# A change to a kernel

A Trainium2 kernel in raw Bass. Each change is traced through the code before it is run; then its result is given, and at the end why.

## The inputs

From the reference program:

~~~python
D_MODEL = 1024
BATCH = 1
SEQ = 1024
DEPTH = 1
PLE_DIM = 256
N_HEADS = 16
N_KV_HEADS = 2
HEAD_DIM = 64
GROUP = N_HEADS // N_KV_HEADS
ATTN_WIDTH = N_HEADS * HEAD_DIM
KV_WIDTH = N_KV_HEADS * HEAD_DIM
CONV_WIDTH = D_MODEL
CONV_KERNEL = 31
WINDOW = 128
BLOCK = 128
ROPE_DIM = HEAD_DIM // 4
ROPE_THETA = 500000.0
N_BRANCH = 2
EPS = 1e-6
MAX_POS_OFFSET = 1024
COL_SIZES = (CONV_WIDTH, CONV_WIDTH, CONV_WIDTH,
             ATTN_WIDTH, KV_WIDTH, KV_WIDTH, ATTN_WIDTH,
             D_MODEL, D_MODEL)
IN_WIDTH = sum(COL_SIZES)
kernel_name = "hybrid_conformer_conv_swa_sink_gated_merge"
_drawn_inputs = setup_inputs
def setup_inputs(seed: int = 0) -> dict:
    key = jax.random.key(seed)
    ks = jax.random.split(key, 20)
    f32 = jnp.float32
    x = jax.random.normal(ks[0], (BATCH, SEQ, D_MODEL), f32)
    p = jax.random.normal(ks[1], (DEPTH, BATCH, SEQ, PLE_DIM), f32)
    offsets = jax.random.randint(ks[2], (BATCH, 1), 0, MAX_POS_OFFSET, dtype=jnp.int32)
    positions = offsets + jnp.arange(SEQ, dtype=jnp.int32)[None, :]
    w_in = jax.random.normal(ks[3], (DEPTH, D_MODEL, IN_WIDTH), f32) * D_MODEL ** -0.5
    ln_pre = 1.0 + 0.05 * jax.random.normal(ks[4], (DEPTH, D_MODEL), f32)
    ln_post = 1.0 + 0.05 * jax.random.normal(ks[5], (DEPTH, D_MODEL), f32)
    w_dw = jax.random.normal(ks[6], (DEPTH, CONV_KERNEL, CONV_WIDTH), f32) * CONV_KERNEL ** -0.5
    b_dw = 0.02 * jax.random.normal(ks[7], (DEPTH, CONV_WIDTH), f32)
    conv_ln_g = 1.0 + 0.05 * jax.random.normal(ks[8], (DEPTH, CONV_WIDTH), f32)
    conv_ln_b = 0.02 * jax.random.normal(ks[9], (DEPTH, CONV_WIDTH), f32)
    w_pw = jax.random.normal(ks[10], (DEPTH, CONV_WIDTH, CONV_WIDTH), f32) * CONV_WIDTH ** -0.5
    sinks = 0.5 * jax.random.normal(ks[11], (DEPTH, N_HEADS), f32)
    w_br_conv = jax.random.normal(ks[12], (DEPTH, CONV_WIDTH, D_MODEL), f32) * CONV_WIDTH ** -0.5
    w_br_attn = jax.random.normal(ks[13], (DEPTH, ATTN_WIDTH, D_MODEL), f32) * ATTN_WIDTH ** -0.5
    w_out = jax.random.normal(ks[14], (DEPTH, D_MODEL, D_MODEL), f32) * D_MODEL ** -0.5
    w_ple_gate = jax.random.normal(ks[15], (DEPTH, D_MODEL, D_MODEL), f32) * D_MODEL ** -0.5
    w_ple_proj = jax.random.normal(ks[16], (DEPTH, PLE_DIM, D_MODEL), f32) * PLE_DIM ** -0.5
    return {"x": x, "p": p, "positions": positions, "w_in": w_in, "ln_pre": ln_pre,
            "ln_post": ln_post, "w_dw": w_dw, "b_dw": b_dw, "conv_ln_g": conv_ln_g,
            "conv_ln_b": conv_ln_b, "w_pw": w_pw, "sinks": sinks, "w_br_conv": w_br_conv,
            "w_br_attn": w_br_attn, "w_out": w_out, "w_ple_gate": w_ple_gate,
            "w_ple_proj": w_ple_proj}
def setup_inputs(seed=0):
    import zlib
    import numpy as np
    out = dict(_drawn_inputs(seed))
    spreads = {}
    factors = {'conv_ln_b': 4.323, 'sinks': 8.0}
    for name, (base, spread) in spreads.items():
        noise = np.random.default_rng([zlib.crc32(name.encode()), seed]).standard_normal(out[name].shape)
        drawn = base * np.exp(spread * noise) if base else spread * noise
        out[name] = __import__('jax').numpy.asarray(drawn.astype(out[name].dtype))
    for name, factor in factors.items():
        out[name] = (out[name] * factor).astype(out[name].dtype)
    return out
~~~

## The kernel

This version passes the check below. Parts that the changes do not touch are left out, as marked.

~~~python
from contextlib import ExitStack
import concourse.bass as bass
from concourse import mybir
F32 = mybir.dt.float32
F32R = mybir.dt.float32r
I32 = mybir.dt.int32
U32 = mybir.dt.uint32
ALU = mybir.AluOpType
ACT = mybir.ActivationFunctionType
AX_X = mybir.AxisListType.X
P = 128
D = 1024
S = 1024
KT = D // P
HALF = 512
# ... lines 16 to 18 left out
HEADS = 16
NB = S // P
HD = 64
EPS = 1e-6
SCALE = HD ** -0.5
NEG = -3.0e38
# ... lines 25 to 29 left out
C0 = 42
D0 = 50
# ... lines 32 to 38 left out
PLE_STEPS = 2
# ... lines 40 to 44 left out
def build(nc, dram):
    with ExitStack() as ctx:
        def sem(name):
            return ctx.enter_context(nc.semaphore(name))
        KB = 1024
        start = (nc.sbuf_base + 31) // 32 * 32
        RA, RB, RC, RD, RE = (start + 32 * KB * j for j in range(5))
        W = start + 160 * KB
        G = W + 24 * KB
        def at(name, shape, dt, offset):
            return nc.alloc_sbuf_tensor_at(name, [P] + shape, dt, offset=offset)
        h_hi = at("h_hi", [KT, S], F32R, RA)
        h_lo = at("h_lo", [KT, S], F32R, RB)
        ple_out = at("ple_out", [KT, S], F32, RB)
        conv = at("conv", [KT, S], F32, RC)
        qo = at("qo", [KT, S], F32, RD)
        p_raw = at("p_raw", [PLE_KT, S], F32, RD)
        p_hi = at("p_hi", [PLE_KT, S], F32R, RD + 8 * KB)
        p_lo = at("p_lo", [PLE_KT, S], F32R, RD + 16 * KB)
        u_size = (4 * (PAD + S) + 31) // 32 * 32
        u = [at(f"u{j}", [PAD + S], F32, RD + 32 * KB - u_size * (2 - j)) for j in range(2)]
        kdup = at("kdup", [2, S], F32, RE)
        vkeys = at("vkeys", [NB, P], F32, RE + 8 * KB)
        cos_t = at("cos_t", [S], F32, RE + 12 * KB)
        sin_t = at("sin_t", [S], F32, RE + 16 * KB)
        rtmp = at("rtmp", [S], F32, RE + 20 * KB)
# ... lines 71 to 80 stand in the diff
        c_hi = at("c_hi", [KT, S], F32R, RB)
        c_lo = at("c_lo", [KT, S], F32R, RC)
        y_hi = at("y_hi", [KT, S], F32R, RE)
        y_lo = at("y_lo", [KT, S], F32R, RD)
        m_hi = at("m_hi", [KT, S], F32R, RB)
        m_lo = at("m_lo", [KT, S], F32R, RA)
        wout = at("wout", [KT, S], F32, RC)
        x1_hi = at("x1_hi", [KT, S], F32R, RE)
# ... lines 89 to 91 left out
        w_hi = at("w_hi", [2, KT * P], F32R, W + 8 * KB)
        w_lo = at("w_lo", [2, KT * P], F32R, W + 16 * KB)
        tanh_t = at("tanh_t", [S], F32, G)
        diag = at("diag", [NB, P], F32, G)
        diag_ln = at("diag_ln", [NB, P], F32, G + 4 * KB)
        tanh_h = at("tanh_h", [HALF], F32, G + 2 * KB)
        ring_h = at("ring_h", [2, 2, HALF], F32, G + 4 * KB)
# ... lines 99 to 105 stand in the diff
        upper = at("upper", [P], F32, G + 21 * KB)
        upper_q = at("upper_q", [P], F32, G + 21 * KB + 512)
        cols = at("cols", [NCOL], F32, G + 22 * KB)
        small = G + 22 * KB + 4 * ((NCOL + 7) // 8 * 8)
        names = {}
        for name, n in (("half_g", KT), ("half_b", KT), ("mean_sq", 8), ("rstd", 8), ("expo", 8), ("sinks", 16),
                        ("smax", 16), ("nmax", 16), ("esink", 16), ("denom", 16), ("rden", 16)):
# ... lines 113 to 115 left out
        sinks, smax, nmax, esink, denom, rden = (names[n] for n in ("sinks", "smax", "nmax", "esink", "denom", "rden"))
        assert small <= nc.sbuf_usable_end
        psg = ctx.enter_context(nc.psum_tensor("psg", [P, 2, S], F32))
        psb = ctx.enter_context(nc.psum_tensor("psb", [P, 4, HALF], F32))
# ... lines 120 to 125 left out
        w_lo_ready = sem("w_lo_ready")
        tile_done = sem("tile_done")
        ps_free = [sem("ps_free0"), sem("ps_free1")]
        spilled = [sem("spilled0"), sem("spilled1")]
        ple_spilled = [sem(f"ple_spilled{k}") for k in range(KT)]
        gate_loaded = [sem("gate_loaded0"), sem("gate_loaded1")]
        tanh_ready = sem("tanh_ready")
        gated = sem("gated")
        vec = sem("vec")
# ... lines 135 to 149 left out
        bcast_done = sem("bcast_done")
        full_ready = sem("full_ready")
        hi_ready = sem("hi_ready")
        lo_ready = sem("lo_ready")
        conv_done = sem("conv_done")
# ... lines 155 to 162 stand in the diff
        rope_done = sem("rope_done")
        k_dup = sem("k_dup")
        v_turned = sem("v_turned")
        v_ready = sem("v_ready")
        scores_done = sem("scores_done")
        cur_copied = sem("cur_copied")
        prev_used = sem("prev_used")
        max_ready = sem("max_ready")
# ... lines 171 to 177 stand in the diff
        ln_tanh = sem("ln_tanh")
        ln_full = sem("ln_full")
        out_ready = sem("out_ready")
        stored = sem("stored")
        XT, PT, WALL, COLS, CONST, POS, SINKS, OUT = (dram[n] for n in (
# ... lines 183 to 190 stand in the diff
            def __init__(self, eng, s):
                self.eng, self.s, self.base, self.n = eng, s, 0, 0
            def step(self, ins):
                ins.then_inc(self.s, 1)
                self.n += 1
            def wait(self):
                self.eng.wait_ge(self.s, self.base + self.n)
            def enter(self, i, per, first=0):
                self.before, self.per = self.base + self.n, per
                self.base, self.n = (i - first) * per + self.before, 0
            def leave(self, times):
                assert self.n == self.per, (self.n, self.per)
                self.base, self.n = self.before + self.per * times, 0
# ... lines 204 to 209 left out
        def _(sp):
            def load_weights(step, slot, need=None):
                if need is not None:
                    sp.wait_ge(w_lo_ready, need)
                sp.dma_start(w_raw[:, slot, :], WALL[:, step, :]).then_inc(w_loaded[slot], 16)
# ... lines 215 to 222 left out
            sp.dma_start(ident[:], CONST[:, 0, :]).then_inc(consts_loaded, 16)
            sp.dma_start(cols[:], COLS).then_inc(consts_loaded, 16)
            sp.dma_start(upper[:], CONST[:, 1, :]).then_inc(consts_loaded, 16)
            sp.dma_start(upper_q[:], CONST[:, 2, :]).then_inc(consts_loaded, 16)
            sp.dma_start(sinks[:], SINKS).then_inc(consts_loaded, 16)
# ... lines 228 to 242 left out
        def _(pe):
            def product(slot, rhs_hi, rhs_lo, ready=None, kts=KT, wslot=0, wk=0, halves=(0, 1), beside=None):
                for k in range(kts):
# ... lines 246 to 250 left out
                    for n, (w, r) in enumerate(passes):
                        for h in halves:
                            mm = nc.tensor.matmul(psg[:, slot, h * HALF:(h + 1) * HALF],
# ... lines 254 to 257 left out
            def first_pair():
                order = [(0, 0)] + [(slot, k - slot) for k in range(1, KT - 2) for slot in range(2)]
                order += [(0, KT - 2), (0, KT - 1)] + [(1, k) for k in range(KT - 3, KT)]
                for slot, k in order:
# ... lines 262 to 266 left out
                    for n, (w, r) in enumerate(((w_hi, h_hi), (w_lo, h_hi), (w_hi, h_lo))):
                        for h in range(2):
                            mm = nc.tensor.matmul(psg[:, slot, h * HALF:(h + 1) * HALF], w[:, slot, k * P:(k + 1) * P],
# ... lines 270 to 273 left out
            def tile(a2, j, rhs_hi, rhs_lo, ready=None, halves=(0, 1), beside=None):
                pe.wait_ge(w_lo_ready, a2 * 2 + (j + PLE_STEPS + 1))
                pe.wait_ge(ps_free[j], a2 + 4)
                product(j, rhs_hi, rhs_lo, ready, wslot=j, halves=halves, beside=beside)
# ... lines 278 to 291 left out
            def mean_square(ready, count, blocks=range(NB)):
                pe.wait_ge(ready, count)
                for c in blocks:
                    mm = nc.tensor.matmul(psb[:, 2, c:c + 1], sums[:, c * P:(c + 1) * P], ones[:, 0:1],
                                          start=True, stop=True)
                mm.then_inc(msq_done, 1)
            def broadcast(n, banks=(0, 1), source=diag):
                pe.wait_ge(diag_ready, n)
                dg = source[:].rearrange("p c q -> p (c q)")
                for h, bank in enumerate(banks):
                    mm = nc.tensor.matmul(psb[:, bank, :], ones[:], dg[:, h * HALF:(h + 1) * HALF], start=True, stop=True)
                mm.then_inc(bcast_done, 1)
# ... lines 304 to 306 left out
            for t in range(KT):
                if t % 4 == 0:
                    pe.wait_ge(w_lo_ready, t // 4 + 1)
                if t >= 2:
                    pe.wait_ge(ps_free[t % 2], t // 2)
                product(t % 2, p_hi, p_lo, kts=PLE_KT, wslot=t // 4, wk=(t % 4) * PLE_KT,
                        beside=p_tile_ready if t == 0 else None)
# ... lines 314 to 318 left out
            pairs(A0 + 2, Q0, h_hi, h_lo)
            def turn_values(k):
                if k != 1:
                    return
                pe.wait_ge(ps_free[1], 4 + V_TILE // 2 + 1)
                for c in range(NB):
                    mm = nc.tensor.transpose(psb[:, 2 + c // 4, (c % 4) * P:(c % 4 + 1) * P], v_t[:, c * P:(c + 1) * P], ident[:])
                mm.then_inc(v_turned, 1)
# ... lines 327 to 416 stand in the diff
            tile(D0 // 2 + 3, 1, h_hi, h_lo, beside=lambda k: broadcast(2, source=diag_ln) if k == 1 else None)
            pairs(E0, F0, o_hi, o_lo, KT)
            pairs(F0, G0, c_hi, c_lo, 2 * KT)
            pairs(G0, H0, y_hi, y_lo, 3 * KT)
# ... lines 421 to 428 left out
        def _(pool):
            own = Chain(pool, pool_own)
            nc.gpsimd.memset(ones[:], 1.0).then_inc(init_done, 1)
            own.step(nc.gpsimd.memset(expo[:], -0.5))
            def rsqrt(n, c=slice(0, NB)):
                pool.wait_ge(msq_ready, n)
                own.wait()
# ... lines 436 to 440 left out
            own.wait()
            nc.gpsimd.tensor_scalar(cos_t[:], cos_t[:], -2.0, 1.0, ALU.mult, ALU.add).then_inc(trig_ready, 1)
            nc.gpsimd.tensor_scalar(sin_t[:], sin_t[:], cols[:, COL_SGN:COL_SGN + 1], None, ALU.mult).then_inc(trig_ready, 1)
# ... lines 444 to 449 left out
        def _(act):
            def settled():
                act.nop(nofuse=True)
            def high(a2, j):
                act.wait_ge(w_loaded[j % 2], (a2 + j // 2) * 16 + 32)
                act.wait_ge(tile_done, a2 * 2 + (j + KT - 1))
                nc.scalar.activation(w_hi[:, j % 2, :], w_raw[:, j % 2, :], ACT.Copy).then_inc(w_hi_ready, 1)
            def product_done(a2, j):
                act.wait_ge(tile_done, a2 * 2 + (j + KT + 1))
            def read_out(a2, j):
                act.wait_ge(ps_free[j], a2 + 5)
# ... lines 461 to 463 left out
            def spill(dst, slot):
                act.dma_start(dst, ring[:, slot, :]).then_inc(spilled[slot], 16)
# ... lines 466 to 518 left out
            def glu_and_merge(i, first=False):
# ... lines 520 to 522 left out
                nc.scalar.activation(tanh_t[:], psg[:, 0, :], ACT.Tanh, scale=0.5).then_inc(ps_free[0], 1)
# ... lines 524 to 526 left out
                if not first:
                    act.wait_ge(spilled[0], i * 16)
                nc.scalar.activation(ring[:, 0, :], psg[:, 0, :], ACT.Tanh, scale=0.5).then_inc(ps_free[0], 1)
                act.wait_ge(ps_free[0], i * 2 + 6)
# ... lines 531 to 533 left out
                if not first:
                    act.wait_ge(spilled[1], i * 16)
                nc.scalar.activation(ring[:, 1, :], psg[:, 1, :], ACT.Tanh, scale=0.5).then_inc(ps_free[1], 1)
                act.wait_ge(ps_free[1], i * 2 + 6)
# ... lines 538 to 542 left out
            nc.scalar.activation(v_t[:], cos_t[:], ACT.Sin, scale=0.5).then_inc(sin_ready, 1)
# ... lines 544 to 546 left out
            nc.scalar.activation(k_raw[:], psg[:, 0, :], ACT.Copy).then_inc(qk_raw, 1)
            high(K_TILE // 2, 2)
            product_done(K_TILE // 2, 1)
            act.wait_ge(trig_ready, 1)
            nc.scalar.activation(v_t[:], psg[:, 1, :], ACT.Copy).then_inc(ps_free[1], 1)
            def query_pair(i, conv_over=False):
                for j in range(2):
                    high(i + Q0 // 2, j + 1)
                    product_done(i + Q0 // 2, j)
                    if conv_over:
                        act.wait_ge(conv_done, KT + 1)
                    settled()
                    nc.scalar.activation(qo[:, i * 2 + j, :], psg[:, j, :], ACT.Copy).then_inc(qk_raw, 1)
            query_pair(0)
            act.wait_ge(rope_done, 1)
            for g in range(2):
                for half in range(2):
                    act.dma_start(kdup[half * HD:(half + 1) * HD, g, :], k_raw[g * HD:(g + 1) * HD, :]).then_inc(k_dup, 16)
            act.wait_ge(v_turned, 1)
            nc.scalar.activation(vkeys[:].rearrange("p c d -> p (c d)"), psb[:, 2:4, :].rearrange("p b s -> p (b s)"),
# ... lines 567 to 642 stand in the diff
                act.wait_ge(centred, c + 1)
                if c >= 2:
                    act.wait_ge(var_summed, c)
                nc.scalar.activation(ring[:, c % 2, :], conv[:, c, :], ACT.Square).then_inc(sq_made, 1)
            for m in range(KT):
                a2, j = (D0 + m) // 2, m % 2
                product_done(a2, j)
                act.wait_ge(full_ready, m + KT)
                nc.scalar.activation(tanh_t[:], psg[:, j, :], ACT.Tanh, scale=0.5).then_inc(tanh_ready, 1)
                high(a2, j + 2)
                act.wait_ge(full_ready, m + (KT + 1))
                split_high(o_hi, m, qo[:, m, :], 0.5)
# ... lines 655 to 657 left out
            def load_gate(r, slot, a2):
                act.wait_ge(ps_free[slot], a2 + 4)
                act.dma_start(ring[:, slot, :], GATES[:, r, :]).then_inc(gate_loaded[slot], 16)
            def norm_tanh(k):
# ... lines 662 to 664 left out
                nc.scalar.activation((tanh_t, work)[k % 2][:], conv[:, k, :], ACT.Tanh, bias=half_b[:, k:k + 1],
                                     scale=half_g[:, k:k + 1]).then_inc(ln_tanh, 1)
# ... lines 667 to 670 left out
            for m in range(KT):
                a2, j = (E0 + m) // 2, m % 2
                load_gate(m, j, a2)
                if m == 0:
                    act.wait_ge(tile_done, E0 + KT)
# ... lines 676 to 705 left out
            def w_out_tile(a2, j, m, h):
                half = slice(h * HALF, (h + 1) * HALF)
# ... lines 708 to 713 left out
            def x1_high(h, k):
                half = slice(h * HALF, (h + 1) * HALF)
# ... lines 716 to 719 left out
            def gate_tile(a2, j, m, h, more=True, again=True):
                half = slice(h * HALF, (h + 1) * HALF)
# ... lines 722 to 747 left out
        def _(dve):
            own = Chain(dve, vec)
            stt = nc.vector.scalar_tensor_tensor
            def product_done(a2, j):
                dve.wait_ge(tile_done, a2 * 2 + (j + KT + 1))
            def low(step, slot):
                dve.wait_ge(w_hi_ready, step + 1)
                nc.vector.tensor_tensor(w_lo[:, slot, :], w_raw[:, slot, :], w_hi[:, slot, :].bitcast(F32),
                                        ALU.subtract).then_inc(w_lo_ready, 1)
            def tile_low(t):
                low(t + PLE_STEPS, t % 2)
# ... lines 759 to 828 left out
            def conv_steps():
                for i in range(KT):
# ... lines 831 to 847 left out
                    own.wait()
                    nc.vector.tensor_tensor(acc, acc, work[:], ALU.add).then_inc(conv_done, 1)
# ... lines 850 to 861 left out
            def rope(t, slot, count, free):
                dve.wait_ge(qk_raw, count)
                dve.wait_ge(trig_ready, 2)
                dve.nop(nofuse=True)
                nc.vector.stream_shuffle(rtmp[:], psg[:, slot, :], swap).then_inc(ps_free[slot], 1)
                dve.wait_ge(ps_free[slot], free)
                own.step(nc.vector.tensor_tensor(rtmp[:], rtmp[:], sin_t[:], ALU.mult))
                own.step(nc.vector.tensor_tensor(t, t, cos_t[:], ALU.mult))
                own.wait()
                nc.vector.tensor_tensor(t, t, rtmp[:], ALU.add).then_inc(rope_done, 1)
            tile_low(Q0)
            taps(4)
            rope(k_raw[:], 0, 1, K_TILE // 2 + 5)
            for j in range(KT):
                tile_low(Q0 + 1 + j)
                taps(5 if j < 4 else 40)
                dve.wait_ge(rope_done, j + 1)
# ... lines 879 to 946 stand in the diff
            def add_to_variance(c):
                dve.wait_ge(sq_made, c + 1)
                dve.wait_ge(var_summed, c + 1)
                nc.vector.tensor_tensor(sums[:], sums[:], ring[:, c % 2, :], ALU.add).then_inc(var_summed, 1)
            own.wait()
            for m in range(KT):
# ... lines 953 to 959 stand in the diff
                nc.vector.tensor_tensor(qo[:, m, :], qo[:, m, :], work[:], ALU.mult).then_inc(full_ready, 1)
                if m < KT // 2:
                    centre(2 * m)
                    centre(2 * m + 1)
                split_low(o_lo, o_hi, m, qo[:, m, :], m + (KT + 1), 0.5)
# ... lines 965 to 969 left out
            def norm_scale(k):
                dve.wait_ge(bcast_done, 2)
                nc.vector.tensor_tensor(conv[:, k, :], conv[:, k, :], banks01, ALU.mult).then_inc(ln_scaled, 1)
            def norm_finish(k):
                dve.wait_ge(ln_tanh, k + 1)
                own.step(nc.vector.tensor_scalar(conv[:, k, :], conv[:, k, :], col("ln_g", k), col("ln_b", k), ALU.mult, ALU.add))
                own.wait()
                stt(conv[:, k, :], (tanh_t, work)[k % 2][:], 1.0, conv[:, k, :], ALU.add, ALU.mult).then_inc(ln_full, 1)
# ... lines 978 to 982 left out
            for m in range(KT):
# ... lines 984 to 994 left out
                stt(merged[:, m, :], ring[:, j, :], 1.0, psg[:, j, :], ALU.add, ALU.mult).then_inc(ps_free[j], 1)
                tile_low(E0 + m + 2)
            c_low(KT - 1)
            with dve.Fori(0, KT // 2) as i:
                for j in range(2):
# ... lines 1000 to 1002 left out
                    nc.vector.tensor_tensor(work[:], psg[:, j, :], ring[:, j, :], ALU.mult).then_inc(ps_free[j], 1)
# ... lines 1004 to 1017 left out
            def add_square(a2, j, m, h):
                half = slice(h * HALF, (h + 1) * HALF)
# ... lines 1020 to 1022 left out
            def x1_full(h, k):
                half = slice(h * HALF, (h + 1) * HALF)
# ... lines 1025 to 1029 left out
            def x1_low(h, k):
                half = slice(h * HALF, (h + 1) * HALF)
# ... lines 1032 to 1039 left out
            def gate_tile(a2, j, m, h):
                half = slice(h * HALF, (h + 1) * HALF)
# ... lines 1042 to 1074 left out
def kernel(x, p, positions, w_in, ln_pre, ln_post, w_dw, b_dw, conv_ln_g, conv_ln_b,
           w_pw, sinks, w_br_conv, w_br_attn, w_out, w_ple_gate, w_ple_proj):
# ... lines 1077 to 1084 left out
    first = np.stack([glu, val, gconv, gattn], axis=2).reshape(P, 4 * KT, KT * P)
    ple = k_major(np.asarray(w_ple_proj)[0]).reshape(P, PLE_STEPS, KT * P)
    weights = np.concatenate([ple, first, k, v, q, cgate, agate] +
                             [k_major(np.asarray(w)[0]) for w in (w_br_attn, w_pw, w_br_conv, w_out, w_ple_gate)], axis=1)
    per_tile = lambda a: np.asarray(a)[0].reshape(KT, P).T
    taps = np.asarray(w_dw)[0].reshape(TAPS, KT, P).transpose(2, 1, 0).reshape(P, KT * TAPS)
    dim = np.arange(P) % HD
    inv = np.where(dim < 16, (500000.0 ** (-(dim % 8) / 8.0)), 0.0).astype(np.float32)
    sgn = np.where(dim < 8, -1.0, 1.0).astype(np.float32)
    cols = np.concatenate([per_tile(a) for a in (ln_pre, ln_post, conv_ln_g, conv_ln_b, b_dw)] +
# ... lines 1095 to 1101 stand in the diff
        "weights": weights, "cols": cols, "masks": masks,
        "positions": np.broadcast_to(np.asarray(positions), (P, S)),
        "sinks_b": np.broadcast_to(np.asarray(sinks)[0][order], (P, HEADS)),
    }
    arrays = {n: np.ascontiguousarray(a) for n, a in arrays.items()}
# ... lines 1107 to 1115 left out
~~~

## The check

Each version is built for the chip and then run in the instruction-level simulator with its race detector on. The run must end, and the outputs must be finite and agree with the reference within bounds. A version can fail by a data race, a semaphore race, a deadlock, NaN or inf, wrong values, a read of memory that it has not written, or a refusal by the build. The simulator fills memory that was never written with NaN and refuses most reads of bytes that still belong to an earlier tile.

## Change 1, to the kernel above

~~~diff
--- before.py
+++ after.py
@@ -71,10 +71,9 @@
         v_t = at("v_t", [S], F32, RE + 24 * KB)
         k_raw = at("k_raw", [S], F32, RE + 28 * KB)
         probs = at("probs", [HEADS, P], F32, RE + 12 * KB)
-        pt_cur = at("pt_cur", [2, HALF], F32, RE + 20 * KB)
+        pt_all = at("pt_all", [2, HALF], F32, RE + 20 * KB)
         pt_prev = at("pt_prev", [2, HALF], F32, RE + 24 * KB)
-        kblk = at("kblk", [2, 2 * P], F32, RE + 28 * KB)
-        vblk = at("vblk", [2, P], F32, RE + 30 * KB)
+        vstep = at("vstep", [NB - 1, P], F32, RE + 28 * KB)
         o_hi = at("o_hi", [KT, S], F32R, RE)
         o_lo = at("o_lo", [KT, S], F32R, RD)
         merged = at("merged", [KT, S], F32, RA)
@@ -99,7 +98,6 @@
         ring = at("ring", [2, S], F32, G + 4 * KB)
         work = at("work", [S], F32, G + 12 * KB)
         square = at("square", [HALF], F32, G + 14 * KB)
-        q_blk = at("q_blk", [KT, P], F32, G + 12 * KB)
         sums = at("sums", [S], F32, G + 16 * KB)
         ident = at("ident", [P], F32, G + 20 * KB)
         ones = at("ones", [P], F32, G + 20 * KB + 512)
@@ -155,8 +153,9 @@
         csum_done = sem("csum_done")
         x_again = [sem("x_again0"), sem("x_again1")]
         ple_loaded = [sem("ple_loaded0"), sem("ple_loaded1")]
-        qk_ready = sem("qk_ready")
-        vb_ready = sem("vb_ready")
+        vstep_ready = sem("vstep_ready")
+        half_done = sem("half_done")
+        half_free = sem("half_free")
         mean_done = sem("mean_done")
         centred = sem("centred")
         qk_raw = sem("qk_raw")
@@ -171,7 +170,8 @@
         exp_done = sem("exp_done")
         probs_ready = sem("probs_ready")
         turned = sem("turned")
-        pt_ready = sem("pt_ready")
+        pt_masked = sem("pt_masked")
+        pt_copied = sem("pt_copied")
         pv_done = sem("pv_done")
         o_ready = sem("o_ready")
         ln_scaled = sem("ln_scaled")
@@ -183,8 +183,11 @@
             "xT", "pT", "weights", "cols", "masks", "positions", "sinks_b", "outT"))
         GATES, PLE = dram["gates"], dram["ple"]
         banks01 = psb[:, 0:2, :].rearrange("p b s -> p (b s)")
-        def score_banks(gp):
-            return psb[:, 2 * (gp % 2):2 * (gp % 2) + 2, :].rearrange("p b (h k) -> p (b h) k", h=2)
+        def score_banks(jp):
+            return psb[:, 2 * jp:2 * jp + 2, :].rearrange("p b (h k) -> p (b h) k", h=2)
+        turn_bank, out_bank = psg[:, 1, 0:HALF], psg[:, 1, HALF:S]
+        def four(g, jp):
+            return slice(8 * g + 4 * jp, 8 * g + 4 * jp + 4)
         def col(name, k):
             return cols[:, k + COL[name]:k + COL[name] + 1]
         class Chain:
@@ -327,90 +330,104 @@
             tile(Q0 // 2, 0, h_hi, h_lo)
             tile(Q0 // 2, 1, h_hi, h_lo, beside=turn_values)
             pairs(Q0 + 2, C0, h_hi, h_lo)
-            def block_stages(n, first=False):
-                def scores(g):
-                    if g == 0 or first:
-                        pe.wait_ge(qk_ready, n * 2 + (3 if g or not first else 2))
+            def scores(p, jp):
+                n, g = divmod(p, 2)
+                i = 2 * p + jp
+                if n == 0 and jp == 0:
+                    pe.wait_ge(rope_done, 5 + 4 * g)
+                    pe.wait_ge(k_dup, 64)
+                if i == 0:
+                    pe.wait_ge(v_ready, 1)
+                if i >= 2:
+                    pe.wait_ge(prev_used, i - 1)
+                for j2 in range(2):
                     for par in range(2):
-                        if g == 1:
-                            pe.wait_ge(prev_used, n * 4 + (par + 1))
-                        elif not first and par == 0:
-                            pe.wait_ge(pt_ready, n * 4)
-                        elif not first:
-                            pe.wait_ge(o_ready, n * 2)
-                        for j in range(4):
-                            rows = slice(par * HD, par * HD + HD)
-                            c = j % 2 * 2 * P
-                            rhs = kblk[rows, g, P:] if first else kblk[rows, g, :]
-                            mm = nc.tensor.matmul(psb[:, 2 * par + j // 2, c + (P if first else 0):c + 2 * P],
-                                                  q_blk[rows, 4 * g + j, :], rhs, start=True, stop=True)
-                            if j == 3:
-                                mm.then_inc(scores_done, 1)
-                def transposes(g):
-                    pe.wait_ge(probs_ready, n * 2 + (g + 1))
-                    if g == 0:
-                        pe.wait_ge(prev_used, n * 4 + 3)
-                    else:
-                        pe.wait_ge(pt_ready, n * 4 + 2)
-                    for gp in (2 * g, 2 * g + 1):
-                        for j in range(4):
-                            mm = nc.tensor.transpose(psb[:, gp % 2, j * P:(j + 1) * P], probs[:, 4 * gp + j, :], ident[:])
-                        mm.then_inc(turned, 1)
-                def outputs(g):
-                    pe.wait_ge(pt_ready, n * 4 + (2 * g + 2))
-                    if g == 0:
-                        pe.wait_ge(vb_ready, n + 1)
-                    pe.wait_ge(prev_used, n * 4 + 4)
-                    for part, pt in ((1, pt_cur), (0, pt_prev)):
-                        if first and part == 0:
-                            continue
-                        for par in range(2):
-                            mm = nc.tensor.matmul(psb[par * HD:(par + 1) * HD, 2 + g, :], vblk[:, part, g * HD:(g + 1) * HD],
-                                                  pt[:, par, :], start=(part == 1), stop=(part == 0 or first))
-                            if part == 0 or first:
-                                mm.then_inc(pv_done, 1)
-                return scores, transposes, outputs
-            def attention(n, slot, c2, second=False):
-                scores, _, _ = block_stages(n)
-                _, last_transposes, last_outputs = block_stages(n - 1, second)
-                def beside(k):
+                        rows = slice(par * HD, par * HD + HD)
+                        lo = P if n == 0 else 0
+                        mm = nc.tensor.matmul(psb[:, 2 * jp + par, j2 * 2 * P + lo:(j2 + 1) * 2 * P],
+                                              qo[rows, 4 * g + 2 * jp + j2, n * P:(n + 1) * P],
+                                              kdup[rows, g, n * P - P + lo:(n + 1) * P], start=True, stop=True)
+                mm.then_inc(scores_done, 1)
+            def turn(p, jp):
+                n, g = divmod(p, 2)
+                i = 2 * p + jp
+                pe.wait_ge(probs_ready, i + 1)
+                if i == 0:
+                    pe.wait_ge(ps_free[1], C0 // 2 + 4)
+                else:
+                    pe.wait_ge(pt_copied, i)
+                if i > 4:
+                    pe.wait_ge(pt_masked, i - 4)
+                for h in range(4):
+                    mm = nc.tensor.transpose(turn_bank[:, h * P:(h + 1) * P], probs[:, 8 * g + 4 * jp + h, :], ident[:])
+                mm.then_inc(turned, 1)
+            def outputs(p, jp):
+                n, g = divmod(p, 2)
+                i = 2 * p + jp
+                pe.wait_ge(pt_copied, i + 1)
+                if n > 0:
+                    pe.wait_ge(pt_masked, i - 3)
+                    pe.wait_ge(vstep_ready, 1)
+                if jp == 0 and p > 0:
+                    pe.wait_ge(o_ready, p)
+                gs = slice(g * HD, (g + 1) * HD)
+                for par in range(2):
+                    mm = nc.tensor.matmul(out_bank[par * HD:(par + 1) * HD, jp * 2 * P:(jp + 1) * 2 * P], vkeys[:, n, gs],
+                                          pt_all[:, i % 2, par * 2 * P:(par + 1) * 2 * P], start=True, stop=(n == 0))
+                    if n == 0:
+                        mm.then_inc(pv_done, 1)
+                for par in range(2 if n > 0 else 0):
+                    nc.tensor.matmul(out_bank[par * HD:(par + 1) * HD, jp * 2 * P:(jp + 1) * 2 * P], vstep[:, n - 1, gs],
+                                     pt_prev[:, i % 2, par * 2 * P:(par + 1) * 2 * P], start=False,
+                                     stop=True).then_inc(pv_done, 1)
+            def attention(p):
+                n, h = divmod(p, 2)
+                t = C0 + n
+                half = slice(h * HALF, (h + 1) * HALF)
+                scores(p, 0)
+                if h == 0:
+                    pe.wait_ge(w_lo_ready, t + PLE_STEPS + 1)
+                if n == 0:
+                    pe.wait_ge(ps_free[0], C0 // 2 + 4)
+                elif h == 0:
+                    pe.wait_ge(half_free, n)
+                else:
+                    pe.wait_ge(ps_free[(t - 1) % 2], (t - 1) // 2 + 5)
+                for k in range(KT):
                     if k == 2:
-                        last_transposes(0)
-                    elif k == 4:
-                        last_outputs(0)
-                        last_transposes(1)
-                    elif k == 6:
-                        last_outputs(1)
-                        scores(0)
-                        scores(1)
-                tile(c2, slot, h_hi, h_lo, beside=beside)
-            scores, _, _ = block_stages(0, True)
-            pe.wait_ge(v_ready, 1)
-            scores(0)
-            tile(C0 // 2, 0, h_hi, h_lo, beside=lambda k: scores(1) if k == 6 else None)
-            attention(1, 1, C0 // 2, True)
-            with pe.Fori(1, NB // 2) as i:
-                attention(i * 2, 0, i + C0 // 2)
-                attention(i * 2 + 1, 1, i + C0 // 2)
-            _, last_transposes, last_outputs = block_stages(NB - 1)
+                        if p > 0:
+                            turn(p - 1, 0)
+                        scores(p, 1)
+                    elif k == 4 and p > 0:
+                        outputs(p - 1, 0)
+                        turn(p - 1, 1)
+                    elif k == 6 and p > 0:
+                        outputs(p - 1, 1)
+                    for m, (w, r) in enumerate(((w_hi, h_hi), (w_lo, h_hi), (w_hi, h_lo))):
+                        mm = nc.tensor.matmul(psg[:, 0, half], w[:, t % 2, k * P:(k + 1) * P], r[:, k, half],
+                                              start=(k == 0 and m == 0), stop=(k == KT - 1 and m == 2))
+                mm.then_inc((half_done, tile_done)[h], 1)
+            for p in range(2 * NB):
+                attention(p)
             def attention_end(k):
-                if k == 2:
-                    last_transposes(0)
+                if k == 1:
+                    turn(2 * NB - 1, 0)
+                elif k == 2:
+                    outputs(2 * NB - 1, 0)
+                    turn(2 * NB - 1, 1)
                 elif k == 4:
-                    last_outputs(0)
-                    last_transposes(1)
-                elif k == 6:
-                    last_outputs(1)
+                    outputs(2 * NB - 1, 1)
             def conv_mean(k):
                 if k != 1:
                     return
                 pe.wait_ge(csum_done, KT + 1)
-                pe.wait_ge(pt_ready, 4 * NB)
-                pe.wait_ge(o_ready, 2 * NB)
                 for h in range(2):
                     mm = nc.tensor.matmul(psb[:, h, :], ones[:], sums[:, h * HALF:(h + 1) * HALF], start=True, stop=True)
                 mm.then_inc(mean_done, 1)
+            pe.wait_ge(half_free, NB)
+            pe.wait_ge(ps_free[1], D0 // 2 + 4)
             tile(D0 // 2, 0, h_hi, h_lo, beside=attention_end)
+            pe.wait_ge(o_ready, 2 * NB)
             tile(D0 // 2, 1, h_hi, h_lo, beside=conv_mean)
             pairs(D0 + 2, D0 + 6, h_hi, h_lo)
             tile(D0 // 2 + 3, 0, h_hi, h_lo, beside=lambda k: mean_square(var_summed, KT + 1) if k == 1 else None)
@@ -567,76 +584,69 @@
                                  ACT.Copy).then_inc(v_ready, 1)
             query_pair(1)
             query_pair(2, True)
-            act.wait_ge(rope_done, 1 + KT // 2)
-            act.wait_ge(k_dup, 64)
-            nc.scalar.activation(q_blk[:, 0:KT // 2, :], qo[:, 0:KT // 2, 0:P], ACT.Copy).then_inc(qk_ready, 1)
-            nc.scalar.activation(kblk[:, :, P:], kdup[:, :, 0:P], ACT.Copy).then_inc(qk_ready, 1)
             query_pair(KT // 2 - 1)
-            act.wait_ge(rope_done, 1 + KT)
-            nc.scalar.activation(q_blk[:, KT // 2:, :], qo[:, KT // 2:, 0:P], ACT.Copy).then_inc(qk_ready, 1)
-            def load_qk(n):
-                settled()
-                nc.scalar.activation(q_blk[:], qo[:, :, bass.ds(n * P, P)], ACT.Copy).then_inc(qk_ready, 1)
-                settled()
-                nc.scalar.activation(kblk[:], kdup[:, :, bass.ds(n * P - P, 2 * P)], ACT.Copy).then_inc(qk_ready, 1)
-            def load_v(n, first=False):
-                if first:
-                    nc.scalar.activation(vblk[:, 1, :], vkeys[:, 0, :], ACT.Copy).then_inc(vb_ready, 1)
+            def copy_scores(p, jp):
+                n, g = divmod(p, 2)
+                i = 2 * p + jp
+                act.wait_ge(scores_done, i + 1)
+                if n > 0:
+                    act.wait_ge(turned, i - 3)
+                nc.scalar.activation(probs[:, four(g, jp), :], score_banks(jp)[:, :, P:], ACT.Copy).then_inc(cur_copied, 1)
+            def copy_turned(p, jp):
+                i = 2 * p + jp
+                act.wait_ge(turned, i + 1)
+                if i >= 2:
+                    act.wait_ge(pv_done, 2 * (i - 1))
+                nc.scalar.activation(pt_all[:, i % 2, :], turn_bank, ACT.Copy).then_inc(pt_copied, 1)
+            def exps(p):
+                g = p % 2
+                act.wait_ge(max_ready, p + 1)
+                for h in range(8 * g, 8 * g + 8):
+                    nc.scalar.activation(probs[:, h, :], probs[:, h, :], ACT.Exp, bias=nmax[:, h:h + 1], scale=SCALE,
+                                         accum_out=denom[:, h:h + 1])
+                g8 = slice(8 * g, 8 * g + 8)
+                nc.scalar.activation(esink[:, g8], esink[:, g8], ACT.Exp).then_inc(exp_done, 1)
+            def copy_outputs(p):
+                n, g = divmod(p, 2)
+                act.wait_ge(pv_done, 4 * (p + 1))
+                nc.scalar.activation(qo[:, 4 * g:4 * g + 4, n * P:(n + 1) * P],
+                                     out_bank.rearrange("p (m q) -> p m q", m=4), ACT.Copy).then_inc(o_ready, 1)
+            def gate_half(p):
+                n, h = divmod(p, 2)
+                half = slice(h * HALF, (h + 1) * HALF)
+                if h == 0:
+                    act.wait_ge(half_done, n + 1)
+                    if n > 0:
+                        act.wait_ge(half_free, n)
                 else:
-                    settled()
-                    nc.scalar.activation(vblk[:], vkeys[:, bass.ds(n - 1, 2), :], ACT.Copy).then_inc(vb_ready, 1)
-            act.wait_ge(v_ready, 1)
-            load_v(0, True)
-            def attention(n, first, last, c2, slot):
-                def copy_scores(gp):
-                    act.wait_ge(scores_done, n * 4 + (gp + 1))
-                    nc.scalar.activation(probs[:, 4 * gp:4 * gp + 4, :], score_banks(gp)[:, :, P:], ACT.Copy).then_inc(cur_copied, 1)
-                def exps(gp):
-                    for h in range(4 * gp, 4 * gp + 4):
-                        nc.scalar.activation(probs[:, h, :], probs[:, h, :], ACT.Exp, bias=nmax[:, h:h + 1], scale=SCALE,
-                                             accum_out=denom[:, h:h + 1])
-                    if gp % 2 == 1:
-                        g8 = slice(4 * gp - 4, 4 * gp + 4)
-                        nc.scalar.activation(esink[:, g8], esink[:, g8], ACT.Exp).then_inc(exp_done, 1)
-                def outputs(g):
-                    act.wait_ge(pv_done, n * 4 + (2 * g + 2))
-                    settled()
-                    nc.scalar.activation(qo[:, 4 * g:4 * g + 4, bass.ds(n * P, P)],
-                                         psb[:, 2 + g, :].rearrange("p (m q) -> p m q", m=4), ACT.Copy).then_inc(o_ready, 1)
-                if not first:
-                    act.wait_ge(turned, n * 4)
-                copy_scores(0)
-                copy_scores(1)
-                copy_scores(2)
-                act.wait_ge(max_ready, n * 2 + 1)
-                exps(0)
-                copy_scores(3)
-                exps(1)
-                act.wait_ge(max_ready, n * 2 + 2)
-                exps(2)
-                exps(3)
-                product_done(c2, slot)
-                if not first:
-                    act.wait_ge(ps_free[1 - slot], c2 + 4 + slot)
-                nc.scalar.activation(tanh_t[:], psg[:, slot, :], ACT.Tanh, scale=0.5).then_inc(tanh_ready, 1)
-                high(c2, slot + 2)
-                if not last:
-                    load_qk(n + 1)
-                outputs(0)
-                outputs(1)
-                if not last:
-                    load_v(n + 1)
-                read_out(c2, slot)
-                spill(GATES[:, n + KT, :], slot)
-            c2 = C0 // 2
-            high(c2, 1)
-            attention(0, True, False, c2, 0)
-            attention(1, False, False, c2, 1)
-            with act.Fori(1, NB // 2 - 1) as i:
-                attention(i * 2, False, False, i + c2, 0)
-                attention(i * 2 + 1, False, False, i + c2, 1)
-            attention(NB - 2, False, False, c2 + NB // 2 - 1, 0)
-            attention(NB - 1, False, True, c2 + NB // 2 - 1, 1)
+                    product_done((C0 + n) // 2, n % 2)
+                    if n > 0:
+                        act.wait_ge(ps_free[(n - 1) % 2], (C0 + n - 1) // 2 + 5)
+                nc.scalar.activation(tanh_t[:, half], psg[:, 0, half], ACT.Tanh, scale=0.5).then_inc(tanh_ready, 1)
+                if h == 1:
+                    high((C0 + n) // 2, n % 2 + 2)
+            def spill_gate(n):
+                read_out((C0 + n) // 2, n % 2)
+                spill(GATES[:, n + KT, :], n % 2)
+            high(C0 // 2, 1)
+            for p in range(2 * NB):
+                copy_scores(p, 0)
+                if p > 0:
+                    gate_half(p - 1)
+                    copy_turned(p - 1, 0)
+                copy_scores(p, 1)
+                if p > 0:
+                    copy_turned(p - 1, 1)
+                exps(p)
+                if p > 0:
+                    copy_outputs(p - 1)
+                if p > 0 and p % 2 == 0:
+                    spill_gate(p // 2 - 1)
+            gate_half(2 * NB - 1)
+            copy_turned(2 * NB - 1, 0)
+            copy_turned(2 * NB - 1, 1)
+            copy_outputs(2 * NB - 1)
+            spill_gate(NB - 1)
             act.wait_ge(spilled[0], 16 * 12)
             act.wait_ge(spilled[1], 16 * 12)
             def square_conv(c):
@@ -879,68 +889,75 @@
                 rope(qo[:, j, :], j % 2, j + 2, (Q0 + j) // 2 + 5)
             def heads(ap, n):
                 return ap.rearrange("p (a q) -> p a q", a=1).to_broadcast([P, n, P])
-            def attention(n, first, c2, slot):
-                def maxima(gp):
-                    hs = slice(4 * gp, 4 * gp + 4)
-                    dve.wait_ge(cur_copied, n * 4 + (gp + 1))
-                    if first:
-                        stt(probs[:, hs, :], heads(upper_q[:], 4), NEG, probs[:, hs, :], ALU.mult, ALU.add).then_inc(prev_used, 1)
-                    else:
-                        dve.nop(nofuse=True)
-                        nc.vector.copy_predicated(probs[:, hs, :], heads(upper_q[:].bitcast(U32), 4),
-                                                  score_banks(gp)[:, :, 0:P]).then_inc(prev_used, 1)
-                    dve.wait_ge(prev_used, n * 4 + (gp + 1))
-                    own.step(nc.vector.tensor_reduce(smax[:, hs], probs[:, hs, :], AX_X, ALU.max))
-                    if gp % 2 == 1:
-                        g8 = slice(8 * (gp // 2), 8 * (gp // 2) + 8)
-                        own.wait()
-                        own.step(stt(smax[:, g8], smax[:, g8], SCALE, sinks[:, g8], ALU.mult, ALU.max))
-                        own.wait()
-                        own.step(nc.vector.tensor_scalar(nmax[:, g8], smax[:, g8], -1.0, None, ALU.mult))
-                        own.wait()
-                        nc.vector.tensor_tensor(esink[:, g8], sinks[:, g8], smax[:, g8], ALU.subtract).then_inc(max_ready, 1)
-                def normalise(g):
-                    g8 = slice(8 * g, 8 * g + 8)
-                    dve.wait_ge(exp_done, n * 2 + (g + 1))
-                    own.step(nc.vector.tensor_tensor(denom[:, g8], denom[:, g8], esink[:, g8], ALU.add))
-                    own.wait()
-                    own.step(nc.vector.reciprocal(rden[:, g8], denom[:, g8]))
-                    own.wait()
-                    nc.vector.tensor_tensor(probs[:, g8, :], probs[:, g8, :],
-                                            rden[:, g8].rearrange("p (h a) -> p h a", a=1).to_broadcast([P, 8, P]),
+            def maxima(p, jp):
+                n, g = divmod(p, 2)
+                i = 2 * p + jp
+                hs = four(g, jp)
+                dve.wait_ge(cur_copied, i + 1)
+                if n == 0:
+                    stt(probs[:, hs, :], heads(upper_q[:], 4), NEG, probs[:, hs, :], ALU.mult, ALU.add).then_inc(prev_used, 1)
+                else:
+                    nc.vector.copy_predicated(probs[:, hs, :], heads(upper_q[:].bitcast(U32), 4),
+                                              score_banks(jp)[:, :, 0:P]).then_inc(prev_used, 1)
+                dve.wait_ge(prev_used, i + 1)
+                own.step(nc.vector.tensor_reduce(smax[:, hs], probs[:, hs, :], AX_X, ALU.max))
+            def with_sinks(p):
+                g8 = slice(8 * (p % 2), 8 * (p % 2) + 8)
+                own.wait()
+                own.step(stt(smax[:, g8], smax[:, g8], SCALE, sinks[:, g8], ALU.mult, ALU.max))
+                own.wait()
+                own.step(nc.vector.tensor_scalar(nmax[:, g8], smax[:, g8], -1.0, None, ALU.mult))
+                own.wait()
+                nc.vector.tensor_tensor(esink[:, g8], sinks[:, g8], smax[:, g8], ALU.subtract).then_inc(max_ready, 1)
+            def normalise(p):
+                g = p % 2
+                g8 = slice(8 * g, 8 * g + 8)
+                dve.wait_ge(exp_done, p + 1)
+                own.step(nc.vector.tensor_tensor(denom[:, g8], denom[:, g8], esink[:, g8], ALU.add))
+                own.wait()
+                own.step(nc.vector.reciprocal(rden[:, g8], denom[:, g8]))
+                own.wait()
+                for jp in range(2):
+                    hs = four(g, jp)
+                    nc.vector.tensor_tensor(probs[:, hs, :], probs[:, hs, :],
+                                            rden[:, hs].rearrange("p (h a) -> p h a", a=1).to_broadcast([P, 4, P]),
                                             ALU.mult).then_inc(probs_ready, 1)
-                def split_window(g):
-                    for gp in (2 * g, 2 * g + 1):
-                        dve.wait_ge(turned, n * 4 + (gp + 1))
-                        if g == 1 or not first:
-                            dve.wait_ge(pv_done, n * 4 + 2 * g)
-                        ps = psb[:, gp % 2, :].rearrange("p (j q) -> p j q", j=4)
-                        prev = pt_prev[:, gp % 2, :].rearrange("p (j q) -> p j q", j=4)
-                        cur = pt_cur[:, gp % 2, :].rearrange("p (j q) -> p j q", j=4)
-                        own.step(nc.vector.tensor_tensor(prev, ps, heads(upper[:], 4), ALU.mult))
-                        own.wait()
-                        nc.vector.tensor_tensor(cur, ps, prev, ALU.subtract).then_inc(pt_ready, 1)
-                maxima(0)
-                maxima(1)
-                maxima(2)
-                maxima(3)
-                normalise(0)
-                split_window(0)
-                normalise(1)
-                dve.wait_ge(tanh_ready, n + 1)
-                dve.wait_ge(spilled[slot], (c2 - C0 // 2) * 16 + 16 * 8)
-                stt(ring[:, slot, :], tanh_t[:], 1.0, psg[:, slot, :], ALU.add, ALU.mult).then_inc(ps_free[slot], 1)
-                low(c2 * 2 + (slot + 2 + PLE_STEPS), slot)
-                split_window(1)
-            c2 = C0 // 2
+            def mask_turned(p, jp):
+                i = 2 * p + jp
+                if p < 2:
+                    return
+                dve.wait_ge(turned, i + 1)
+                dve.wait_ge(pv_done, 2 * (i - 1))
+                nc.vector.tensor_tensor(pt_prev[:, i % 2, :].rearrange("p (h q) -> p h q", h=4),
+                                        turn_bank.rearrange("p (h q) -> p h q", h=4), heads(upper[:], 4),
+                                        ALU.mult).then_inc(pt_masked, 1)
+            def gate_half(p):
+                n, h = divmod(p, 2)
+                half = slice(h * HALF, (h + 1) * HALF)
+                dve.wait_ge(tanh_ready, p + 1)
+                dve.wait_ge(spilled[n % 2], (n // 2) * 16 + 16 * 8)
+                stt(ring[:, n % 2, half], tanh_t[:, half], 1.0, psg[:, 0, half], ALU.add, ALU.mult).then_inc(
+                    (half_free, ps_free[n % 2])[h], 1)
+                if h == 1:
+                    tile_low(C0 + n + 2)
             tile_low(C0 + 1)
-            attention(0, True, c2, 0)
-            attention(1, False, c2, 1)
-            with dve.Fori(1, NB // 2) as i:
-                own.enter(i, 2 * 16, 1)
-                attention(i * 2, False, i + c2, 0)
-                attention(i * 2 + 1, False, i + c2, 1)
-            own.leave(NB // 2 - 1)
+            dve.wait_ge(v_ready, 1)
+            nc.vector.tensor_tensor(vstep[:], vkeys[:, 0:NB - 1, :], vkeys[:, 1:NB, :], ALU.subtract).then_inc(vstep_ready, 1)
+            for p in range(2 * NB):
+                if p > 0:
+                    normalise(p - 1)
+                maxima(p, 0)
+                if p > 0:
+                    mask_turned(p - 1, 0)
+                maxima(p, 1)
+                with_sinks(p)
+                if p > 0:
+                    mask_turned(p - 1, 1)
+                    gate_half(p - 1)
+            normalise(2 * NB - 1)
+            mask_turned(2 * NB - 1, 0)
+            mask_turned(2 * NB - 1, 1)
+            gate_half(2 * NB - 1)
             def centre(c):
                 dve.wait_ge(mean_done, 1)
                 stt(conv[:, c, :], banks01, -1.0 / D, conv[:, c, :], ALU.mult, ALU.add).then_inc(centred, 1)
@@ -953,7 +970,7 @@
                 a2, j = (D0 + m) // 2, m % 2
                 if m == 6:
                     variance(2)
-                dve.wait_ge(tanh_ready, m + (KT + 1))
+                dve.wait_ge(tanh_ready, m + (2 * KT + 1))
                 stt(work[:], tanh_t[:], 1.0, psg[:, j, :], ALU.add, ALU.mult).then_inc(ps_free[j], 1)
                 tile_low(D0 + m + 2)
                 dve.wait_ge(ps_free[j], a2 + 5)
@@ -1095,7 +1112,7 @@
                           [taps, inv[:, None], sgn[:, None]], axis=1)
     part, free = np.arange(P)[:, None], np.arange(P)[None, :]
     masks = np.stack([part == free, part > free, free > part], axis=1).astype(np.float32)
-    order = [2 * (4 * g + j) + par for g in range(2) for par in range(2) for j in range(4)]
+    order = [2 * (4 * g + 2 * jp + j2) + par for g in range(2) for jp in range(2) for par in range(2) for j2 in range(2)]
     arrays = {
         "xT": np.asarray(x)[0].T.reshape(KT, P, S).transpose(1, 0, 2),
         "pT": np.asarray(p)[0, 0].T.reshape(PLE_KT, P, S).transpose(1, 0, 2),
~~~

### Trace

Step 1. Hunks in order.
- Tiles: `pt_cur` becomes `pt_all` (RE+20K). `kblk` and `vblk` go; `vstep` [7,128] F32 is placed at RE+28K. `q_blk` is removed.
- Semaphores: `qk_ready`, `vb_ready` and `pt_ready` go; `vstep_ready`, `half_done`, `half_free`, `pt_masked` and `pt_copied` come.
- Views: `score_banks(jp)` covers psb banks 2jp and 2jp+1. `turn_bank` and `out_bank` are the two halves of psg slot 1.
- PE: attention is unrolled over 16 half-blocks p. Scores read `qo` and `kdup` directly, and the gate product uses psg slot 0 in halves.
- ACT: the `q_blk`/`kblk`/`vblk` copies are removed with their waits; `copy_turned`, `gate_half` and `copy_outputs` come.
- DVE: `vstep` subtraction, `mask_turned`, per-half gate.
- `tanh_ready` offset becomes 2*KT+1, and the head `order` changes.

Step 2. Sizes in the RE region. `kdup` is 0 to 8K, `vkeys` 8 to 12K, `probs` 12 to 20K (16*128*4 = 8192 bytes), `pt_all` 20 to 24K, `pt_prev` 24 to 28K, `vstep` 28K to 28K+3584. The older tenants are `cos_t` 12 to 16K, `sin_t` 16 to 20K, `rtmp` 20 to 24K, `v_t` 24 to 28K and `k_raw` 28 to 32K. Each new tile is therefore laid over an old one, and the last reader of the old one must be ordered before the first writer of the new one. No total grows.

Step 3. Head order. Scores put (g, jp, par, j2) at bank 2jp+par, columns j2*256. `score_banks` flattens (b h), so head slot 8g+4jp+2par+j2 holds tile 4g+2jp+j2, parity par. The new `order` has the same nesting. `out_bank` columns jp*256+j2*128 with partitions par*64 give m = 2jp+j2, matching `qo[:, 4 * g:4 * g + 4, ...]`. The indices agree.

Step 4. The window algebra. `pt_all` times V_n plus (upper masked) times (V_{n-1} - V_n) gives current weights on V_n and previous weights on V_{n-1}. `vstep` is `vkeys[0:7]` minus `vkeys[1:8]`, and block n uses index n-1. The signs are right. For n = 0 only the first product runs, with stop=True, and the upper part of `probs` is pushed to NEG, so its weights are zero.

Step 5. The waits that left with the removed ACT block are `rope_done, 1 + KT // 2`, `k_dup, 64`, `rope_done, 1 + KT` and `v_ready, 1`. All stood on ACT before the first `copy_scores`. Their replacements on PE are `pe.wait_ge(rope_done, 5 + 4 * g)`, `pe.wait_ge(k_dup, 64)` and `pe.wait_ge(v_ready, 1)`. For p = 0 the rope wait is 5: keys plus tiles 0 to 3. Only p = 1 waits for 9.

Step 6. Does the first write of `probs` still follow the last read of `cos_t`? ACT runs `query_pair(KT // 2 - 1)`, then `high(C0 // 2, 1)`, then `copy_scores(0, 0)`.
- That copy waits `scores_done` 1 and writes `probs[:, 0:4, :]`, RE+12K to 14K, the first half of `cos_t`.
- `scores_done` 1 comes from PE after `rope_done` 5.
- DVE still has ropes of tiles 4 to 7 ahead, each reading all of it: `nc.vector.tensor_tensor(t, t, cos_t[:], ALU.mult)`.

Step 7. Could another wait order it? PE issues scores after tile C0-1 = 41, which is query tile 7. That tile waits `ps_free[1]` at a2+4 with a2 = 20, so it follows tile 5's release from slot 1, not the rope of 6 or 7.
- `high(21, 1)` waits tile_done 42+8 = 50, the completion of tile 41. This is PE progress again, with no rope behind it.
- Tile 7's rope starts only after `qk_raw` 9, which ACT raises in `query_pair(3)`. ACT then does one `high` and goes on to `copy_scores`.
- DVE has a shuffle and a sine multiply before it reads `cos_t`.

Nothing makes ACT wait for `rope_done` 9, so an ACT write and a DVE read of RE+12K to 14K are unordered. `copy_scores(0, 1)` takes 14 to 16K and has the same exposure: `scores(0, 1)` adds no rope wait.

Step 8. The same question for `vstep` over `k_raw`. DVE waits only `dve.wait_ge(v_ready, 1)` before writing 3584 bytes at RE+28K. The four DMAs `act.dma_start(kdup[...], k_raw[...])` read those bytes. `v_ready` is raised by an ACT instruction after those DMAs are issued, not after they complete; the Trainium skill's DMA page makes the full semaphore count the only evidence of completion. The sole printed `k_dup` wait is on PE in `scores`, first met in `scores(0, 0)`, and DVE meets that chain only at `maxima(0, 0)`, after `vstep`. The preceding `tile_low(C0 + 1)` waits on `w_hi_ready`, which carries no `k_dup`. This is a second unordered pair.

Step 9. `turn_bank` for p of 2 and above. `copy_turned` on ACT and `mask_turned` on DVE both start from `turned` i+1 and neither waits for the other, so two engines may read psg bank 2 at the same time. The PSUM page of the Trainium skill counts a ScalarE read with a VectorE read on one bank and quadrant as a collision. This is a third exposure.

Step 10. Remaining places, briefly.
- Turn reuse: turn i waits `pt_copied` i and, past i = 4, `pt_masked` i-4; masking starts at i = 4, so this counts exactly mask i-1.
- Scores i waits `prev_used` i-1, the same jp two back.
- `pt_all` slot i%2 waits `pv_done` 2(i-1), which covers outputs i-2.
- `out_bank` reuse waits `o_ready` p.
- Row tiles par 0 and 1 go to separate banks; `out_bank` start flags are per quadrant, and the jp = 0 group is closed before jp = 1 starts.
- `tanh_ready`: one per half gives 16, so m + 17 in the next loop fits.
- Gate halves: at p = 2, PE waits `half_free` 1, raised by DVE after gate half 0. At p = 3 it waits `ps_free[0]` at 21+5, raised by half 1 of n = 0. No cycle shows.

Step 11. Weighing. No build refusal or deadlock was found. The earliest faults are the unordered pairs around the start of attention: `vstep` over `k_raw` and `probs` over `cos_t`. Both are missing orderings on every schedule. The `cos_t` one may also corrupt the rotation of late query tiles, but a race detector would be expected to report the accesses before values are compared. The forecast is a data race.

Verdict before the run: it fails with a data race (chance of passing: 4 in 100).

### Result

The version failed with a data race.

~~~text
RaceCondition: Single-core race (core 0)
WRITE(probs_66) without proper synchronization with prior op READ(cos_t_61) which is DVE instruction #388, but this WRITE is only synchronized with DVE instructions through #385.
Prior Instruction I-5186 : DVE TensorTensor out=[dt.float32@qo_53_set+6144:[[8192, 128], [1, 1024]]] in=[dt.float32@qo_53_set+6144:[[8192, 128], [1, 1024]], dt.float32@cos_t_61_set:[[1024, 128], [1, 1024]]] op=AluOpType.mult  update:S[vec]++1
Current Instruction I-3288 : ACT Activation wait:S[scores_done]>=1 out=[dt.float32@probs_66_set:[[2048, 128], [1, 512]]] in=[dt.float32@psb_set+128:[[2048, 128], [256, 4], [1, 128]], 0, 1, 0] func=ActivationFunctionType.Copy  update:S[cur_copied]++1
~~~

## Trying a fix

Steps 6 and 7: ACT I-3288 writes `probs` having seen DVE only through #385; #388 still reads `cos_t`. ACT needs `rope_done` 9 again. Likewise mended: step 8's missing `k_dup`, step 9's bank sharing, and a last `gate_half` queued behind masks that PE cannot feed.

~~~diff
--- before.py
+++ after.py
@@ -586,4 +586,5 @@
             query_pair(2, True)
             query_pair(KT // 2 - 1)
+            act.wait_ge(rope_done, 1 + KT)
             def copy_scores(p, jp):
                 n, g = divmod(p, 2)
@@ -927,5 +928,5 @@
                 if p < 2:
                     return
-                dve.wait_ge(turned, i + 1)
+                dve.wait_ge(pt_copied, i + 1)
                 dve.wait_ge(pv_done, 2 * (i - 1))
                 nc.vector.tensor_tensor(pt_prev[:, i % 2, :].rearrange("p (h q) -> p h q", h=4),
@@ -943,4 +944,5 @@
             tile_low(C0 + 1)
             dve.wait_ge(v_ready, 1)
+            dve.wait_ge(k_dup, 64)
             nc.vector.tensor_tensor(vstep[:], vkeys[:, 0:NB - 1, :], vkeys[:, 1:NB, :], ALU.subtract).then_inc(vstep_ready, 1)
             for p in range(2 * NB):
@@ -956,7 +958,7 @@
                     gate_half(p - 1)
             normalise(2 * NB - 1)
+            gate_half(2 * NB - 1)
             mask_turned(2 * NB - 1, 0)
             mask_turned(2 * NB - 1, 1)
-            gate_half(2 * NB - 1)
             def centre(c):
                 dve.wait_ge(mean_done, 1)
~~~

All nine ropes now precede `probs`, and all four key DMAs precede `vstep`. The printed end would deadlock: PE waits `ps_free[1]` 29, raised by `gate_half(15)`, while DVE waits `turned` 31 from `turn(15, 0)`, behind that PE wait. Step 10 missed it; moving the gate first breaks the cycle. Masks now follow ACT's copies, which do not wait for the same mask. Left-out lines remain the main risk, but the counts agree, so passing is likely. Chance of passing: 85 in 100.

The patched version passed the check.

The run confirms that the full rope count on ACT ends the reported race; the patched version was not run on a chip. The patch cures it, giving up any overlap of the first score copies with the last ropes, and of ACT's copy and DVE's mask out of `turn_bank`. The `k_dup`, `pt_copied` and `gate_half` hunks were not tested alone, so the run proves none of them.

## Why change 1 failed

The rule comes from the message and the code: a write over an earlier tile's bytes must be ordered after every read of those bytes that needs the earlier tile's values. Before the change, ACT passed `act.wait_ge(rope_done, 1 + KT)` before its first `copy_scores`; that wait left with the `q_blk` copies.

A chip would be exposed too: the Trainium skill's architecture page calls unsynchronised access to the same memory by parallel engines a real hazard.

The trace in hindsight. The forecast was right. Steps 5 to 7 decided it and reached the reported pair.

Step 6, "DVE still has ropes of tiles 4 to 7 ahead": at the copy only tiles 6 and 7 can remain, since step 7's release of tile 5 follows rope 4, and `tile_low(Q0 + 7)`, which tile 7 needs, follows tile 5's cosine read. Step 7's "with no rope behind it" is false for the same reason: the cosine reads of tiles 0 to 5 stand behind tile 41's completion, and only those of tiles 6 and 7 do not. Step 7 also takes tile 7's waits from `tile`, while the body of `pairs` is left out; this correction rests on the same reading, and the message fits it, since its read at `qo` element 6144 is tile 6's. Step 7's "the same exposure" for `copy_scores(0, 1)` is too wide: `scores(0, 1)` stands behind PE's wait for `w_lo_ready` 45, which `tile_low(Q0 + 8)` raises after tile 6's cosine read, so only tile 7's read remains there.

Step 10, "No cycle shows", is false, as the try found: the first PE wait for `ps_free[1]` at 29 stands before `attention_end`, while DVE queues the gate that raises it behind masks fed from there. The race ended the failing run before that deadlock could show. The patched version moves `gate_half` forward.

Steps 8 and 9 hold in code but go unreported; the patched version adds `dve.wait_ge(k_dup, 64)` and makes each mask wait for `pt_copied`.

To carry over. When waits are removed, with staging copies or otherwise, and a tile overlays an older one, check that they did not also cover the older tile's last readers, comparing what every remaining wait orders with the full count (here `rope_done` 5, and by other waits the cosine reads through tile 5, against 9). When work is reordered across engines, trace the final trip's waits as a cycle too.
